# A change to a kernel

A Trainium2 kernel in Tile. Each change is traced through the code before it is run; then its result is given, and at the end why.

## The inputs

From the reference program:

~~~python
D_MODEL = 1024
BATCH = 1
SEQ = 1024
DEPTH = 1
GRID_W = 64
CTX_LEN = 256
FF_HALF = 2816
F_GROUPS = 4
F_GROUP_DIM = 128
F_WIDTH = F_GROUPS * F_GROUP_DIM
M_HEADS = 4
M_HEAD_DIM = 256
M_WIDTH = M_HEADS * M_HEAD_DIM
CONV_K = 3
CHUNK = 128
N_ADA = 9
EPS = 1e-6
COL_F = 0
COL_Q = COL_F + F_WIDTH
COL_K = COL_Q + M_WIDTH
COL_V = COL_K + M_WIDTH
COL_O = COL_V + M_WIDTH
COL_GATES = COL_O + M_WIDTH
COL_BR = COL_GATES + 4 * M_HEADS
IN_WIDTH = COL_BR + 2 * D_MODEL
kernel_name = "hybrid_fourier_mlstm_dit_layer"
_drawn_inputs = setup_inputs
def setup_inputs(seed: int = 0) -> dict:
    key = jax.random.key(seed)
    ks = jax.random.split(key, 20)
    nrm = lambda k, shape, s: jax.random.normal(k, shape, jnp.float32) * s
    D = D_MODEL
    b_in = nrm(ks[10], (DEPTH, IN_WIDTH), 0.02)
    f_bias = jnp.linspace(3.0, 6.0, M_HEADS, dtype=jnp.float32)
    b_in = b_in.at[:, COL_GATES + M_HEADS:COL_GATES + 2 * M_HEADS].add(f_bias)
    b_in = b_in.at[:, COL_GATES + 3 * M_HEADS:COL_GATES + 4 * M_HEADS].add(f_bias)
    return {
        "x": nrm(ks[0], (BATCH, SEQ, D), 1.0),
        "c": nrm(ks[1], (BATCH, D), 1.0),
        "ctx": nrm(ks[2], (BATCH, CTX_LEN, D), 1.0),
        "c_ctx": nrm(ks[3], (D,), 1.0),
        "w_ada": nrm(ks[4], (DEPTH, D, N_ADA * D), D ** -0.5),
        "b_ada": nrm(ks[5], (DEPTH, N_ADA * D), 0.02),
        "norm_g": 1.0 + nrm(ks[6], (DEPTH, 6, D), 0.05),
        "w13_a": nrm(ks[7], (DEPTH, D, 2 * FF_HALF), D ** -0.5),
        "w2_a": nrm(ks[8], (DEPTH, FF_HALF, D), FF_HALF ** -0.5),
        "w_in": nrm(ks[9], (DEPTH, D, IN_WIDTH), D ** -0.5),
        "b_in": b_in,
        "conv_w": nrm(ks[11], (DEPTH, CONV_K, 2 * M_WIDTH), CONV_K ** -0.5),
        "conv_b": nrm(ks[12], (DEPTH, 2 * M_WIDTH), 0.02),
        "head_g": 1.0 + nrm(ks[13], (DEPTH, M_WIDTH), 0.05),
        "w_four": nrm(ks[14], (DEPTH, F_WIDTH, D), F_WIDTH ** -0.5),
        "w_mproj": nrm(ks[15], (DEPTH, M_WIDTH, D), M_WIDTH ** -0.5),
        "w_out": nrm(ks[16], (DEPTH, D, D), D ** -0.5),
        "w13_b": nrm(ks[17], (DEPTH, D, 2 * FF_HALF), D ** -0.5),
        "w2_b": nrm(ks[18], (DEPTH, FF_HALF, D), FF_HALF ** -0.5),
    }
def setup_inputs(seed=0):
    import zlib
    import numpy as np
    out = dict(_drawn_inputs(seed))
    spreads = {}
    factors = {'ctx': 3.633, 'conv_b': 8.0, 'head_g': 3.81}
    for name, (base, spread) in spreads.items():
        noise = np.random.default_rng([zlib.crc32(name.encode()), seed]).standard_normal(out[name].shape)
        drawn = base * np.exp(spread * noise) if base else spread * noise
        out[name] = __import__('jax').numpy.asarray(drawn.astype(out[name].dtype))
    for name, factor in factors.items():
        out[name] = (out[name] * factor).astype(out[name].dtype)
    return out
~~~

## The kernel

This version passes the check below. Parts that the changes do not touch are left out, as marked.

~~~python
import math
from collections import deque
from contextlib import ExitStack
import numpy as np
import concourse.bass as bass
import concourse.tile as tile
from concourse import mybir
F32 = mybir.dt.float32
F32R = mybir.dt.float32r
AF = mybir.ActivationFunctionType
ALU = mybir.AluOpType
P = 128
D = 1024
ND = D // P
SEQ = 1024
CTX = 256
TB = 512
NB = SEQ // TB
FF = 2816
NF = FF // P
HEADS = 4
DH = 256
NCH = SEQ // P
NCC = CTX // P
EPS = 1e-6
C_Q, C_K, C_V, C_O, C_G, C_BR = 512, 1536, 2560, 3584, 4608, 4624
SLOT = 514
NEG = -1.0e30
class Kernel:
    def __init__(self, tc, es, a, out):
        self.tc, self.nc, self.a, self.out = tc, tc.nc, a, out
        pool = lambda name, **kw: es.enter_context(tc.tile_pool(name=name, bufs=1, **kw))
        self.sb = pool("sb")
        self.ps = pool("ps", space=bass.MemoryType.PSUM)
        self.dr = pool("dr", space=bass.MemoryType.DRAM)
        self.n = 0
        self.bg = deque()
        self.ahead = deque()
        self.rate = 1.0
        self.credit = 0.0
    def tick(self, part):
        self.credit = min(self.credit + self.rate * part, 8.0)
        while self.bg and self.credit >= 1.0:
            try:
                next(self.bg[0])
                self.credit -= 1.0
            except StopIteration:
                self.bg.popleft()
    def drain(self):
        while self.bg:
            for _ in self.bg.popleft():
                pass
    def later(self, *gens, rate=1.0):
        self.bg.extend(gens)
        self.rate = rate
    def name(self, s):
        self.n += 1
        return f"{s}_{self.n}"
    def const(self, shape, name, dt=F32):
        return self.sb.tile(shape, dt, tag=name, name=name)
    SLOTS = {"u": 16, "g": 36, "st": 4, "m": 4, "o": 8, "t": 3, "b": 2, "rb": 2, "acc": 1, "ld": 2, "wa": 2}
    def slot(self, tag, dt=F32, shape=None):
        t = self.sb.tile([P, SLOT], dt, tag=tag, bufs=self.SLOTS[tag], name=self.name(tag))
        return t if shape is None else t[:, :shape]
    def s512(self, tag, dt=F32):
        return self.slot(tag, dt)[:, :TB]
    def mm(self):
        return self.ps.tile([P, TB], F32, tag="mm", bufs=4, name=self.name("mm"))
    def aux(self, tag="aux"):
        return self.ps.tile([P, TB], F32, tag=tag, bufs=2, name=self.name(tag))
    def gslot(self, f):
        return self.s512("g" if f < 18 else "st" if f < 20 else "m", F32R)
    def scratch(self, shape, name):
        return self.dr.tile(shape, F32, tag=name, name=name)
    def small(self, shape, name, bufs=2, dt=F32):
        return self.sb.tile(shape, dt, tag=name, bufs=bufs, name=self.name(name))
    def wload(self, srcs):
        raw = self.sb.tile([P, 1024], F32, tag="wr", bufs=3, name=self.name("wr"))
        a = srcs[0].shape[1]
        o = 0
        for x in srcs:
            b = x.shape[2]
            self.nc.sync.dma_start(raw[:, : a * sum(y.shape[2] for y in srcs)].rearrange(
                "p (a b) -> p a b", a=a)[:, :, o : o + b], x)
            o += b
        return raw
    def wunit(self, src):
        nc = self.nc
        srcs = src if isinstance(src, list) else [src]
        a = srcs[0].shape[1]
        bs = [x.shape[2] for x in srcs]
        raw = self.ahead.popleft() if self.ahead else self.wload(srcs)
        hi = self.sb.tile([P, 1024], F32R, tag="wh", bufs=3, name=self.name("wh"))
        lo = self.sb.tile([P, 1024], F32R, tag="wl", bufs=3, name=self.name("wl"))
        rv, hv, lv = (t[:, : a * sum(bs)].rearrange("p (a b) -> p a b", a=a) for t in (raw, hi, lo))
        nc.scalar.copy(hv, rv)
        nc.vector.tensor_tensor(lv, rv, hv.bitcast(F32), op=ALU.subtract)
        return hv, lv
    def split_act(self, hi, lo, src):
        self.nc.scalar.copy(hi, src)
        self.nc.vector.tensor_tensor(lo, src, hi.bitcast(F32), op=ALU.subtract)
    def mm3(self, out, st, mv, first, last):
        sh, sl = st
        mh, ml = mv
        mul = self.nc.tensor.matmul
        mul(out, sh, mh, start=first, stop=False)
        mul(out, sh, ml, start=False, stop=False)
        mul(out, sl, mh, start=False, stop=last)
    def setup(self):
        nc, a = self.nc, self.a
        self.ident = self.const([P, P], "ident")
# ... lines 112 to 121 left out
        nc.gpsimd.memset(self.mhalf, -0.5)
        def rows(parts, n, name, eng):
            t = self.s512("ld")
            r0 = 0
# ... lines 126 to 150 left out
        self.prm = rows(
            [flat(a["conv_w"][0]), a["conv_b"][0], a["head_g"][0], b[C_Q:C_V], b[C_O:C_G], b[C_BR:]],
            112, "cc", nc.gpsimd)
# ... lines 154 to 214 left out
    def ada_cols(self, row, streams, ch, hf):
        nc = self.nc
        pc = self.aux()
        for d in range(4):
            nc.tensor.transpose(pc[:, 2 * d : 2 * d + 2], row[:2, d * P : (d + 1) * P], self.ident[:2, :2])
        j = slice(ch * 8 + hf * 4, ch * 8 + hf * 4 + 4)
        pv = pc[:, :8].rearrange("p (d s) -> p d s", s=2)
        for s in streams:
            nc.vector.tensor_tensor(self.ada[s][:, j], pv[:, :, s], self.b_ada[:, j], op=ALU.add)
    def pre(self, s, i, halves=(0, 1)):
        nc = self.nc
        key = ("pre", s, i)
        if key not in self.sgl:
            self.sgl[key] = self.const([P, ND], f"pre{s}{i}")
        t = self.sgl[key]
        ada, g = self.ada[s], self.norm_g
        o, n = 4 * halves[0], 4 * len(halves)
        nc.vector.scalar_tensor_tensor(
            t[:, o : o + n], ada[:, (3 * i + 1) * 8 + o : (3 * i + 1) * 8 + o + n], 1.0,
            g[:, 2 * i * 8 + o : 2 * i * 8 + o + n], op0=ALU.add, op1=ALU.mult)
        return t, ada[:, 3 * i * 8 : 3 * i * 8 + 8]
    def post(self, s, i):
        nc = self.nc
        t = self.const([P, ND], f"post{s}{i}")
        nc.vector.scalar_tensor_tensor(
            t, self.ada[s][:, (3 * i + 2) * 8 : (3 * i + 3) * 8], 1.0 if i == 1 else 0.5,
            self.norm_g[:, (2 * i + 1) * 8 : (2 * i + 2) * 8], op0=ALU.mult, op1=ALU.mult)
        return t
    def rstd_of(self, ssq, n, width, name=None):
        nc = self.nc
        t = self.small([P, 16], "rs_t", bufs=4)
        nc.vector.tensor_scalar(t[:, :n], ssq, 1.0 / width, EPS, op0=ALU.mult, op1=ALU.add)
        r = self.const([P, n], name) if name else self.small([P, 16], "rs_r", bufs=4)[:, :n]
        nc.gpsimd.tensor_tensor(r, t[:, :n], self.mhalf[:, :n], op=ALU.pow)
        return r
    def rows_bcast(self, rstd, n):
        pt = self.aux()
        for j in range(n):
            self.nc.tensor.matmul(pt[:, j * P : (j + 1) * P], rstd[:, j : j + 1].to_broadcast([P, P]), self.ident,
                                  start=True, stop=True)
        return pt[:, : n * P]
    def sumsq(self, tiles, T, out, name=None):
        nc = self.nc
        acc = self.slot("acc")[:, :T]
        for d in range(ND):
            if d == 0:
                nc.scalar.activation(acc, tiles[d], AF.Square)
            else:
                sq = self.slot("b")[:, :T]
                nc.scalar.activation(sq, tiles[d], AF.Square)
                nc.vector.tensor_tensor(acc, acc, sq, op=ALU.add)
            yield
        n = T // P
        pt = self.aux()
        for j in range(n):
            nc.tensor.matmul(pt[:, j : j + 1], acc[:, j * P : (j + 1) * P], self.ones, start=True, stop=True)
        out.append(self.rstd_of(pt[:, :n], n, D, name))
    def load_x(self, src, T, name, out, keep=False):
        nc = self.nc
        n = T // P
        xT = self.scratch([D, T], f"xT_{name}")
        ssq = self.small([P, 16], "x_ssq")
        tiles = [self.slot("o")[:, :T] for _ in range(ND)] if keep else []
        for j0 in range(0, n, 2):
            xs = {}
            for j in range(2):
                for hf in range(2):
                    x = xs[j, hf] = self.s512("g" if keep else "o")
                    r = (j0 + j) * P
                    nc.sync.dma_start(x, src[r : r + P, hf * TB : (hf + 1) * TB])
                    junk = self.s512("b")
                    q = 2 * (j0 + j) + hf
                    nc.scalar.activation(junk, x, AF.Square, accum_out=ssq[:, q : q + 1])
                yield
            for d0 in range(0, ND, 2):
                pt = self.aux("qc" if d0 % 4 else "aux")
                for i in range(2):
                    for j in range(2):
                        o = i * 256 + j * P
                        c = ((d0 + i) % 4) * P
                        nc.tensor.transpose(pt[:, o : o + P], xs[j, d0 // 4][:, c : c + P], self.ident)
                pv = pt.rearrange("p (i t) -> p i t", i=2)
                tok = slice(j0 * P, (j0 + 2) * P)
                if keep:
                    for i in range(2):
                        nc.scalar.copy(tiles[d0 + i][:, tok], pv[:, i, :])
                else:
                    o = self.s512("o")
                    nc.scalar.copy(o, pt)
                    nc.gpsimd.dma_start(xT[d0 * P : (d0 + 2) * P, tok].rearrange("(i p) t -> p i t", p=P),
                                        o.rearrange("p (i t) -> p i t", i=2))
                yield
        tot = self.small([P, 16], "x_tot")
        sv = ssq[:, : 2 * n].rearrange("p (j h) -> p j h", h=2)
        nc.vector.tensor_tensor(tot[:, :n], sv[:, :, 0], sv[:, :, 1], op=ALU.add)
        out += [xT, self.rstd_of(tot[:, :n], n, D, f"rx_{name}"), tiles]
    def spill(self, scr, tiles):
        for d, t in enumerate(tiles):
            self.nc.sync.dma_start(scr[d * P : (d + 1) * P, :], t)
            yield
    def prenorm(self, tiles, rstd, T, s, i, u, stages=None):
        nc = self.nc
        hi, lo = u
        pt = self.rows_bcast(rstd[0], T // P)
        rb = self.slot("rb")[:, :T]
        nc.scalar.copy(rb, pt)
        if stages is None:
            sc, sh = self.pre(s, i)
        for d in range(ND):
            if stages is not None and d % 4 == 0:
                hf = next(stages)
                sc, sh = self.pre(s, i, (hf,))
# ... lines 327 to 333 left out
    def reload(self, scr, T, c0=0):
        def f(d):
            t = self.slot("ld")[:, :T]
            self.nc.gpsimd.dma_start(t, scr[d * P : (d + 1) * P, c0 : c0 + T])
            return t
        return f
    def new_u(self, tag="u"):
        hs = [self.s512(tag, F32R) for _ in range(ND)]
        ls = [self.s512(tag, F32R) for _ in range(ND)]
        return hs, ls
    def ffn_in(self, w13, uh, ul):
# ... lines 345 to 347 left out
        for f in range(NF):
            ab = []
            for col in (f * P, FF + f * P):
                ww = self.wunit(w[:, :, col : col + P])
                pt = self.mm()
                for k in range(ND):
                    self.tick(1 / 8)
                    self.mm3(pt, (ww[0][:, k, :], ww[1][:, k, :]), (uh[k], ul[k]), k == 0, k == ND - 1)
                ab.append(pt)
            sil = self.s512("t")
            nc.scalar.activation(sil, ab[0], AF.Silu)
            nc.vector.tensor_tensor(sil, ab[1], sil, op=ALU.mult)
            gh, gl = self.gslot(f), self.gslot(f)
            self.split_act(gh, gl, sil)
            g.append((gh, gl))
        return g
    def proj_out(self, w2, g):
# ... lines 365 to 367 left out
        for dp in range(ND // 2):
# ... lines 369 to 372 left out
                    k = k0 + kk
                    self.tick(1 / 4)
                    for j in range(2):
                        c = slice(j * P, (j + 1) * P)
                        self.mm3(pd[j], (wh[:, kk, c], wl[:, kk, c]), g[k], k == 0, k == nk - 1)
            for j in range(2):
                o = self.s512("o")
                self.nc.scalar.copy(o, pd[j])
                res.append(o)
        return res
    def gain(self, s, i):
        if ("post", s, i) not in self.sgl:
            self.sgl["post", s, i] = self.post(s, i)
        return self.sgl["post", s, i]
    def residual(self, o, T, s, i, base, scr=None, c0=0, r=None, name=None):
        nc = self.nc
        q = []
        yield from self.sumsq(o, T, q)
        sg = self.gain(s, i)
        pt = self.rows_bcast(q[0], T // P)
        rb = self.slot("rb")[:, :T]
        nc.scalar.copy(rb, pt)
        for d in range(ND):
            b = base(d)
            yield
            nc.vector.tensor_tensor(o[d], o[d], rb, op=ALU.mult)
            nc.vector.scalar_tensor_tensor(o[d], o[d], sg[:, d : d + 1], b, op0=ALU.mult, op1=ALU.add)
            if scr is not None:
                nc.gpsimd.dma_start(scr[d * P : (d + 1) * P, c0 : c0 + T], o[d])
        if r is not None:
            yield from self.sumsq(o, T, r, name)
    def ffn_ctx_in(self, w13, uh, ul):
        nc = self.nc
        w = w13.rearrange("(k p) c -> p k c", p=P)
        g = []
        for c in range(6):
            wid = 512 if c < 5 else 256
            if c < 5:
                halves = [[self.mm(), self.mm()], [self.mm(), self.mm()]]
            else:
                halves = [[self.mm(), self.mm()]]
            for k0 in range(0, ND, 2):
                cols = [h * FF + c * 512 for h in range(2)]
                wk = w[:, k0 : k0 + 2, :]
                if c < 5:
                    units = [wk[:, :, o : o + 512] for o in cols]
                else:
                    units = [[wk[:, :, o : o + 256] for o in cols]]
                for h, src in enumerate(units):
                    ww = self.wunit(src)
                    for kk in range(2):
                        k = k0 + kk
                        self.tick(1 / 2)
                        for tt in range(2):
                            s = slice(tt * P, (tt + 1) * P)
                            self.mm3(halves[h][tt], (uh[k][:, s], ul[k][:, s]), (ww[0][:, kk, :], ww[1][:, kk, :]),
                                     k == 0, k == ND - 1)
            gt = []
            for tt in range(2):
                pa = halves[0][tt][:, :wid]
                pb = halves[1][tt][:, :wid] if c < 5 else halves[0][tt][:, 256:512]
                sil = self.s512("t")
                nc.scalar.activation(sil[:, :wid], pa, AF.Silu)
                nc.vector.tensor_tensor(sil[:, :wid], pb, sil[:, :wid], op=ALU.mult)
                gt.append(sil)
            for f2 in range(wid // 256):
                pt = self.aux()
                for i in range(2):
                    for tt in range(2):
                        o = i * 256 + tt * P
                        s = (2 * f2 + i) * P
                        nc.tensor.transpose(pt[:, o : o + P], gt[tt][:, s : s + P], self.ident)
                tag = "uuuuggssmmw"[len(g) // 2]
                tag = {"u": "u", "g": "g", "s": "st", "m": "m", "w": "wa"}[tag]
                gh, gl = self.s512(tag, F32R), self.s512(tag, F32R)
                self.split_act(gh, gl, pt)
                for i in range(2):
                    g.append((gh[:, i * 256 : (i + 1) * 256], gl[:, i * 256 : (i + 1) * 256]))
        return g
    def ffn_ctx_out(self, w2, g):
        nc = self.nc
        w = w2.rearrange("(k p) c -> p k c", p=P)
        pd = [[self.mm(), self.mm()], [self.mm(), self.mm()]]
        for k in range(NF):
            wh, wl = self.wunit(w[:, k : k + 1, :])
            self.tick(1)
            for tt in range(2):
                s = slice(tt * P, (tt + 1) * P)
                for h in range(2):
                    c = slice(h * TB, (h + 1) * TB)
                    self.mm3(pd[tt][h], (g[k][0][:, s], g[k][1][:, s]), (wh[:, 0, c], wl[:, 0, c]),
                             k == 0, k == NF - 1)
        ssq = self.small([P, 16], "x_ssq")
        os = []
        for tt in range(2):
            for h in range(2):
                o = self.s512("o")
                nc.vector.tensor_copy(o, pd[tt][h])
                junk = self.s512("b")
                nc.scalar.activation(junk, o, AF.Square, accum_out=ssq[:, 2 * tt + h : 2 * tt + h + 1])
                os.append(o)
        return os, ssq
    def ctx_residual(self, os, ssq, base, scr, r):
        nc = self.nc
        tot = self.small([P, 16], "x_tot")
        sv = ssq[:, :4].rearrange("p (j h) -> p j h", h=2)
        nc.vector.tensor_tensor(tot[:, :2], sv[:, :, 0], sv[:, :, 1], op=ALU.add)
        rstd = self.rstd_of(tot[:, :2], 2, D)
        for tt in range(2):
            for h in range(2):
                nc.vector.tensor_scalar_mul(os[2 * tt + h], os[2 * tt + h], rstd[:, tt : tt + 1])
            yield
        sg = self.gain(1, 0)
        res = []
        for d in range(ND):
            pt = self.aux()
            for tt in range(2):
                c = (d % 4) * P
                nc.tensor.transpose(pt[:, tt * P : (tt + 1) * P], os[2 * tt + d // 4][:, c : c + P], self.ident)
            b = base(d)
            yield
            o = self.slot("o")[:, :CTX]
            nc.vector.scalar_tensor_tensor(o, pt[:, :CTX], sg[:, d : d + 1], b, op0=ALU.mult, op1=ALU.add)
            nc.gpsimd.dma_start(scr[d * P : (d + 1) * P, :], o)
            res.append(o)
        yield from self.sumsq(res, CTX, r, "rc1")
    def conv(self, xs, T, ct, out):
        nc = self.nc
        w = lambda i: self.cv[:, i, ct : ct + 1]
        t = self.slot("t")[:, :T]
        nc.vector.tensor_scalar(t, xs[:, 1 : T + 1], w(1), w(3), op0=ALU.mult, op1=ALU.add)
        nc.vector.scalar_tensor_tensor(t, xs[:, 0:T], w(0), t, op0=ALU.mult, op1=ALU.add)
        nc.vector.scalar_tensor_tensor(t, xs[:, 2 : T + 2], w(2), t, op0=ALU.mult, op1=ALU.add)
        th = self.slot("t")[:, :T]
        nc.scalar.activation(th, t, AF.Tanh, scale=1.0 if ct < 8 else 16.0)
        nc.vector.scalar_tensor_tensor(out, th, 1.0, t, op0=ALU.add, op1=ALU.mult)
    def tok_major(self, wcol, stat, ntt, sinks):
        w = self.a["w_in"][0].rearrange("(k p) c -> p k c", p=P)
        ps = [self.mm() for _ in range(ntt)]
        for k0 in range(0, ND, 2):
            ww = self.wunit(w[:, k0 : k0 + 2, wcol : wcol + 512])
            for kk in range(2):
                k = k0 + kk
                self.tick(1 / 2)
                for tt in range(ntt):
                    self.mm3(ps[tt], stat(k, tt), (ww[0][:, kk, :], ww[1][:, kk, :]), k == 0, k == ND - 1)
        for tt in range(ntt):
            sinks(tt, ps[tt])
    def bias_row(self, col, tag="rb"):
        t = self.s512(tag)
        self.nc.gpsimd.dma_start(t, self.a["b_in"][0][col : col + 512].unsqueeze(0).to_broadcast([P, 512]))
        return t
    def v_sink(self, v, nchunk, base, brow):
        nc = self.nc
        def sink(tt, pt):
            c = base + tt
            for i in range(2):
                t = v[i][c // 2][:, (c % 2) * 257 : (c % 2) * 257 + 257]
                nc.vector.tensor_tensor(t[:, :256], pt[:, i * 256 : (i + 1) * 256], brow[:, i * 256 : (i + 1) * 256],
                                        op=ALU.add)
                nc.gpsimd.memset(t[:, 256:257], 1.0)
        return sink
    def gate_weights(self):
        nc = self.nc
        raw = self.sb.tile([P, 1024], F32, tag="wr", bufs=3, name=self.name("wr"))
        hi = self.sb.tile([P, 1024], F32R, tag="wh", bufs=3, name=self.name("wh"))
        lo = self.sb.tile([P, 1024], F32R, tag="wl", bufs=3, name=self.name("wl"))
# ... lines 540 to 549 left out
    def gate_rows(self, psums, T, m0, full, nm):
        nc = self.nc
        R = 36
        n = T // P
        NC = n * len(psums)
# ... lines 555 to 562 left out
        for hb, ps in enumerate(psums):
# ... lines 564 to 606 left out
        mo = self.const([R, 1], f"mo_{nm}")
# ... lines 608 to 615 left out
        db = self.const([P, 8, NC], f"db_{nm}")
        nc.gpsimd.dma_start(db, ds.unsqueeze(0).to_broadcast([P, 8, NC]))
        nq = 4 if full else 1
        cols = self.const([P, nq, NC, 8], f"cols_{nm}")
        for hb, (b, r, cm, e) in enumerate(halves):
            v3 = lambda t: t.rearrange("p (c t) -> p c t", t=P)
            bc = lambda t: t[:, hb * n : (hb + 1) * n].unsqueeze(2).to_broadcast([R, n, P])
            qs = []
            wk = r
            nc.vector.tensor_tensor(v3(wk), v3(r), bc(ml), op=ALU.subtract)
            nc.scalar.activation(wk, wk, AF.Exp)
            qs.append(wk)
            if full:
                M = cm
# ... lines 630 to 635 left out
                qs += [e, b, M]
            for q, t in enumerate(qs):
                pt = self.aux()
                for j in range(n):
                    nc.tensor.transpose(pt[:, j * R : (j + 1) * R], t[:, j * P : (j + 1) * P], self.ident[:R, :R])
                pv = pt[:, : n * R].rearrange("p (c r) -> p c r", r=R)
                for i, c in enumerate((0, 32)):
                    nc.vector.tensor_copy(cols[:, q, hb * n : (hb + 1) * n, i * 4 : i * 4 + 4], pv[:, :, c : c + 4])
        return cols, rs, db, mo
    def state_keys(self, ktok, wk):
        kw = self.small([P, DH], "kw")
        self.nc.scalar.activation(kw, ktok, AF.Copy, scale=wk)
        return kw
    def state_step(self, kw, vaug, dec, C, new):
        nc = self.nc
        for i in range(2):
            pt = self.aux()
            nc.tensor.matmul(pt[:, :257], kw[:, i * P : (i + 1) * P], vaug, start=True, stop=True)
            s = slice(i * 257, (i + 1) * 257)
            if C is None:
                nc.vector.tensor_copy(new[:, s], pt[:, :257])
            else:
                nc.vector.scalar_tensor_tensor(new[:, s], C[:, s], dec, pt[:, :257], op0=ALU.mult, op1=ALU.add)
    def ctx_project(self, u):
        nc = self.nc
        uh, ul = u
        stat = lambda k, tt: (uh[k][:, tt * P : (tt + 1) * P], ul[k][:, tt * P : (tt + 1) * P])
        gw = self.gate_weights()
        pg = self.mm()
        for k in range(ND):
            self.mm3(pg[:100, :CTX], (gw[0][:, k, :], gw[1][:, k, :]), (uh[k], ul[k]), k == 0, k == ND - 1)
        gates = self.gate_rows([pg], CTX, None, False, "c")
        kt = [self.slot("u") for _ in range(HEADS)]
        va = [self.slot("o") for _ in range(HEADS)]
        for c in range(2):
            raw = [None, None]
            def sink(tt, pt):
                raw[tt] = self.s512("u")
                nc.scalar.copy(raw[tt], pt)
            self.tok_major(C_K + c * 512, stat, 2, sink)
            for f in range(4):
                ct = 4 * c + f
                pt = self.aux()
                for tt in range(2):
                    nc.tensor.transpose(pt[:, tt * P : (tt + 1) * P], raw[tt][:, f * P : (f + 1) * P], self.ident)
                xs = self.slot("wa")
                nc.gpsimd.memset(xs[:, 0:1], 0.0)
                nc.gpsimd.memset(xs[:, CTX + 1 : CTX + 2], 0.0)
                nc.scalar.activation(xs[:, 1 : CTX + 1], pt[:, :CTX], AF.Identity, bias=self.prm[:, 80 + ct : 81 + ct])
                kf = self.slot("ld")[:, :CTX]
                self.conv(xs, CTX, 8 + ct, kf)
                pt = self.aux()
                for tt in range(2):
                    nc.tensor.transpose(pt[:, tt * P : (tt + 1) * P], kf[:, tt * P : (tt + 1) * P], self.ident)
                h, i = ct // 2, ct % 2
                dst = kt[h][:, :512].rearrange("p (c d) -> p c d", c=2)[:, :, i * P : (i + 1) * P]
                nc.vector.tensor_copy(dst, pt[:, :256].rearrange("p (c d) -> p c d", c=2))
        for c in range(2):
            br = self.bias_row(C_V + c * 512)
            self.tok_major(C_V + c * 512, stat, 2, self.v_sink([[va[2 * c]], [va[2 * c + 1]]], 2, 0, br))
        cols, rs, db, mo = gates
        self.cst = self.scratch([HEADS * 2, P, SLOT], "cst")
        for h in range(HEADS):
            for d in range(2):
                C = None
                i = d * 4 + h
                for c in ((0, 1), (1, 0))[d]:
                    N = C if C is not None else self.slot("st")
                    kw = self.state_keys(kt[h][:, c * 256 : (c + 1) * 256], cols[:, 0, c, i : i + 1])
                    self.state_step(kw, va[h][:, c * 257 : (c + 1) * 257], db[:, i, c : c + 1], C, N)
                    C = N
                nc.gpsimd.dma_start(self.cst[h * 2 + d], C)
        self.m0 = mo
    def feat_major(self, col, u2, sink):
        w = self.a["w_in"][0].rearrange("(k p) c -> p k c", p=P)
        ww = self.wunit(w[:, :, col : col + P])
        ps = [self.mm() for _ in range(NB)]
        for b in range(NB):
            for k in range(ND):
                self.tick(1 / 16)
                self.mm3(ps[b], (ww[0][:, k, :], ww[1][:, k, :]), (u2[b][0][k], u2[b][1][k]), k == 0, k == ND - 1)
        sink(ps)
    def gate_proj(self, col, pc, scr, r, u2):
        nc = self.nc
        def sink(ps):
            for b in range(NB):
                t = self.s512("b")
                nc.scalar.activation(t, ps[b], AF.Tanh, bias=self.hp[:, pc : pc + 1], scale=0.5)
                nc.gpsimd.dma_start(scr[r * P : (r + 1) * P, b * TB : (b + 1) * TB], t)
        self.feat_major(col, u2, sink)
    def qk_proj(self, ct, u2):
        nc = self.nc
        outs = [self.s512("u") for _ in range(NB)]
        def sink(ps):
            xs = [self.slot("wa") for _ in range(NB)]
            bias = self.prm[:, 72 + ct : 73 + ct]
            ev = lambda o, i: nc.scalar.activation(o, i, AF.Identity, bias=bias)
            nc.gpsimd.memset(xs[0][:, 0:1], 0.0)
            nc.gpsimd.memset(xs[1][:, TB + 1 : TB + 2], 0.0)
            ev(xs[0][:, 1 : TB + 1], ps[0])
            ev(xs[1][:, 1 : TB + 1], ps[1])
            nc.vector.tensor_copy(xs[1][:, 0:1], xs[0][:, TB : TB + 1])
            nc.vector.tensor_copy(xs[0][:, TB + 1 : TB + 2], xs[1][:, 1:2])
            for b in range(NB):
                self.conv(xs[b], TB, ct, outs[b])
        self.feat_major(C_Q + ct * P, u2, sink)
        return outs
    def mlstm_head(self, h, q, k, v, gates):
        nc = self.nc
        cols, rs, db, _ = gates
        at = lambda t, i, c: t[i][c // 4][:, (c % 4) * P : (c % 4 + 1) * P]
        col = lambda qn, c, d: cols[:, qn, c, d * 4 + h : d * 4 + h + 1]
        col2 = lambda qn, c: cols[:, qn, c, :].rearrange("p (d h) -> p d h", d=2)[:, :, h]
        st = []
        for d in range(2):
            t = self.slot("st")
            nc.sync.dma_start(t, self.cst[h * 2 + d])
            st.append(t)
        ktok = [None] * 4
        kt = lambda c: ktok[c // 2][:, (c % 2) * 256 : (c % 2) * 256 + 256]
        va = lambda c: v[c // 2][:, (c % 2) * 257 : (c % 2) * 257 + 257]
        def tokens(c):
            if ktok[c // 2] is None:
                ktok[c // 2] = self.slot("g")
            pt = self.aux()
            for i in range(2):
                nc.tensor.transpose(pt[:, i * P : (i + 1) * P], at(k, i, c), self.ident)
            nc.scalar.copy(kt(c), pt[:, :256])
        Cf = st[0]
        Cb = {NCH - 1: st[1]}
        kw = {}
# ... lines 767 to 779 left out
        def weights(c):
            A, B = self.s512("m"), self.s512("m")
            W = A[:, :256].rearrange("p (d s) -> p d s", d=2)
            SW = A[:, 256:512].rearrange("p (d s) -> p d s", d=2)
# ... lines 784 to 789 left out
            S = self.aux()
# ... lines 791 to 818 left out
            work[c] = A, B, den
        def turn(c):
            A, B, den = work[c]
            pt = self.aux()
            nc.tensor.transpose(pt[:, :P], B[:, :P], self.ident)
            nc.scalar.copy(B[:, P : 2 * P], pt[:, :P])
        def values(c):
            A, B, den = work[c]
            hh = B[:, 256:512]
            pv = self.aux()
            nc.tensor.matmul(pv[:, :DH], B[:, P : 2 * P], va(c)[:, :DH], start=True, stop=True)
            nc.vector.tensor_tensor(hh, pv[:, :DH], hh, op=ALU.add)
            nc.scalar.activation(A[:, :DH], hh, AF.Square, accum_out=den[:, 10:11])
            rstd = self.rstd_of(den[:, 10:11], 1, DH)
            nc.vector.tensor_scalar_mul(hh, hh, rstd)
        def store(c):
            A, B, den = work.pop(c)
            hh = B[:, 256:512]
            pt = self.aux()
            for i in range(2):
                nc.tensor.transpose(pt[:, i * P : (i + 1) * P], hh[:, i * P : (i + 1) * P], self.ident)
            hT = B[:, :256].rearrange("p (i t) -> p i t", i=2)
            for i in range(2):
                j = 64 + 2 * h + i
                nc.scalar.activation(hT[:, i, :], pt[:, i * P : (i + 1) * P], AF.Copy, scale=self.hp[:, j : j + 1])
            dst = self.hn[h * DH : (h + 1) * DH, c * P : (c + 1) * P].rearrange("(i p) t -> p i t", p=P)
            nc.gpsimd.dma_start(dst, hT)
        while q[1] is None:
            yield
        kw[0] = self.state_keys(kt(0), col(0, 0, 0))
        for c in range(NCH + 1):
            if c < NCH:
                weights(c)
                yield
                turn(c)
            if c > 0:
                store(c - 1)
            yield
            if c < NCH:
                values(c)
                if c + 1 < NCH - 1:
                    kw[c + 1] = self.state_keys(kt(c + 1), col(0, c + 1, 0))
                yield
    def fourier_cols(self, u2):
        nc = self.nc
        kc = self.s512("m")
        nc.sync.dma_start(kc[:, :256], self.a["dft64"])
        self.z1 = [self.scratch([SEQ, 512], f"z1_{i}") for i in range(2)]
        br = self.bias_row(0, "st")
        for b in range(NB):
            def sink(tt, pt):
                z = self.s512("t")
                nc.vector.tensor_tensor(z, pt, br, op=ALU.add)
                for i in range(2):
                    po = self.aux()
                    nc.tensor.matmul(po, kc[:, i * P : (i + 1) * P], z, start=True, stop=True)
                    o = self.s512("t")
                    nc.scalar.copy(o, po)
                    r0 = b * TB + tt * P
                    nc.gpsimd.dma_start(self.z1[i][r0 : r0 + P, :], o)
            self.tok_major(0, lambda k, tt: (u2[b][0][k][:, tt * P : (tt + 1) * P], u2[b][1][k][:, tt * P : (tt + 1) * P]),
                           4, sink)
    def fourier_rest(self):
        nc = self.nc
        kr, kh = self.s512("rb"), self.s512("rb")
        nc.sync.dma_start(kr, self.a["dft16"])
        nc.sync.dma_start(kh[:, :256], self.a["dft128"])
        self.yf = self.scratch([4, P, 8, P], "yf")
        for j in range(8):
            zz = []
            for i in range(2):
                t = self.s512("ld")
                nc.sync.dma_start(t, self.z1[i].rearrange("(r c) h -> r c h", c=64)[:, j * 8 : (j + 1) * 8, :])
                zz.append(t)
            Y = [self.s512("acc"), self.s512("b")]
            for g2 in range(2):
                pt = self.mm()
                for gg in range(2):
                    g = 2 * g2 + gg
                    for i in range(2):
                        nc.tensor.matmul(pt[:, gg * 256 : (gg + 1) * 256], zz[i][:, g * P : (g + 1) * P],
                                         kr[:, i * 256 : (i + 1) * 256], start=i == 0, stop=i == 1)
                pv = pt.rearrange("p (g i t) -> p g i t", g=2, i=2)
                for i in range(2):
                    dst = Y[i].rearrange("p (g t) -> p g t", g=4)[:, 2 * g2 : 2 * g2 + 2, :]
                    (nc.scalar.copy if i else nc.vector.tensor_copy)(dst, pv[:, :, i, :])
            pt = self.mm()
            for i in range(2):
                nc.tensor.matmul(pt, kh[:, i * P : (i + 1) * P], Y[i], start=i == 0, stop=i == 1)
            o = self.s512("b")
            nc.scalar.copy(o, pt)
            nc.gpsimd.dma_start(self.yf[:, :, j, :].rearrange("g p t -> p g t"), o.rearrange("p (g t) -> p g t", g=4))
    def merge(self, b):
# ... lines 912 to 914 left out
        for g in range(4):
            t = self.s512("ld")
            src = self.yf[g].rearrange("p j (r c) -> p j r c", c=8)[:, :, b * 8 : (b + 1) * 8, :]
            nc.gpsimd.dma_start(t.rearrange("p (j r c) -> p j r c", j=8, r=8), src)
            tv = t.rearrange("p (j r c) -> p r j c", j=8, r=8)
            h, l = self.s512("g", F32R), self.s512("g", F32R)
            v = lambda x: x.rearrange("p (r j c) -> p r j c", r=8, j=8)
            nc.scalar.copy(v(h), tv)
            nc.vector.tensor_tensor(v(l), tv, v(h).bitcast(F32), op=ALU.subtract)
            yf.append((h, l))
        for d in range(ND):
            rows = slice(d * P, (d + 1) * P)
            t, o = self.s512("ld"), self.s512("wa")
            nc.gpsimd.dma_start(t, self.hn[rows, c0 : c0 + TB])
            nc.gpsimd.dma_start(o, self.th_o[rows, c0 : c0 + TB])
# ... lines 930 to 961 left out
    def store_out(self, hs, b):
        nc = self.nc
        for j in range(TB // P):
            for hf in range(2):
                pt = self.aux()
                for i in range(4):
                    nc.tensor.transpose(pt[:, i * P : (i + 1) * P], hs[hf * 4 + i][:, j * P : (j + 1) * P], self.ident)
                o = self.s512("t")
                (nc.scalar.copy if hf else nc.vector.tensor_copy)(o, pt)
                r = b * TB + j * P
                nc.gpsimd.dma_start(self.out[0, r : r + P, hf * TB : (hf + 1) * TB], o)
                yield
    def to_tokens(self, scr, b, dst):
        nc = self.nc
        for d in range(ND):
# ... lines 977 to 1064 left out
        def enter(b):
            u2.append(self.new_u("g"))
            yield from self.prenorm(self.reload(self.h1, TB, b * TB), r1[b], TB, 0, 1, u2[b])
        self.later(enter(0), enter(1), rate=1.0)
# ... lines 1069 to 1071 left out
        self.later(self.ctx_residual(os, ssq, self.reload(xc[0], CTX), self.h1c, rc1), rate=2.0)
# ... lines 1073 to 1082 left out
        self.later(self.prenorm(self.reload(self.h1c, CTX), rc1, CTX, 1, 1, uc), rate=2.0)
# ... lines 1084 to 1086 left out
        gates = self.gate_rows(pg, TB, self.m0, True, "l")
# ... lines 1088 to 1137 left out
_INS = ["x", "c", "ctx", "c_ctx", "w_ada", "b_ada", "norm_g", "w13_a", "w2_a", "w_in", "b_in", "conv_w", "conv_b",
        "head_g", "w_four", "w_mproj", "w_out", "w13_b", "w2_b"]
def constants():
    def cs(n):
        i = np.arange(n)
        ph = 2.0 * np.pi * ((i[:, None] * i[None, :]) % n) / n
        return np.cos(ph), np.sin(ph)
# ... lines 1145 to 1157 left out
def emit(tc, a, out):
    with ExitStack() as es:
        k = Kernel(tc, es, a, out)
        k.run()
        return k
def kernel(**inputs):
# ... lines 1164 to 1169 left out
    for n, x in host.items():
        arrays[f"in_{n}_dram"] = x
        a[n] = nc.dram_tensor(f"in_{n}_dram", x.shape, mybir.dt.from_np(x.dtype), kind="ExternalInput").ap()
    out = nc.dram_tensor("out_0_dram", (1, SEQ, D), F32, kind="ExternalOutput").ap()
# ... lines 1174 to 1178 left out
~~~

## The check

Each version is built for the chip and then run in the instruction-level simulator with its race detector on. The run must end, and the outputs must be finite and agree with the reference within bounds. A version can fail by a data race, a semaphore race, a deadlock, NaN or inf, wrong values, a read of memory that it has not written, or a refusal by the build. The simulator fills memory that was never written with NaN and refuses most reads of bytes that still belong to an earlier tile. Tile gives a tile its slot at its first write; tiles of one tag take their slots in the order in which the code first writes them, while other ready work may be reordered; a deadlock over slots is found when the kernel is built. The race detector takes semaphore waits and drains, with what follows from them, as order. Queue order serves between TensorE's matmuls and transposes, except in the row-tile case below; on another engine it does not order a compute instruction's write after an earlier compute instruction's read, whatever the distance. It also counts as data races, when nothing orders them, two engines on one PSUM bank and 32-partition quadrant, reads included; two matmuls from different row tiles of one tiling mode into one bank and quadrant; and two Pool instructions in which different Q7 cores both read or both write the same 16 partitions, the cores being counted from each operand's start partition. A wait on an engine's compute instruction covers its earlier compute instructions. Most reads of SBUF or PSUM bytes last written under another tensor's name are refused, padding included.

## Change 1, to the kernel above

~~~diff
--- before.py
+++ after.py
@@ -36,9 +36,19 @@
         self.n = 0
         self.bg = deque()
         self.ahead = deque()
+        self.deferred = deque()
         self.rate = 1.0
         self.credit = 0.0
+    def defer(self, fn, parts=1.0):
+        self.deferred.append([parts, fn])
+    def flush(self):
+        while self.deferred:
+            self.deferred.popleft()[1]()
     def tick(self, part):
+        for d in self.deferred:
+            d[0] -= part
+        while self.deferred and self.deferred[0][0] <= 0:
+            self.deferred.popleft()[1]()
         self.credit = min(self.credit + self.rate * part, 8.0)
         while self.bg and self.credit >= 1.0:
             try:
@@ -47,9 +57,11 @@
             except StopIteration:
                 self.bg.popleft()
     def drain(self):
+        self.flush()
         while self.bg:
             for _ in self.bg.popleft():
                 pass
+            self.flush()
     def later(self, *gens, rate=1.0):
         self.bg.extend(gens)
         self.rate = rate
@@ -269,6 +281,7 @@
         for j in range(n):
             nc.tensor.matmul(pt[:, j : j + 1], acc[:, j * P : (j + 1) * P], self.ones, start=True, stop=True)
         out.append(self.rstd_of(pt[:, :n], n, D, name))
+        yield
     def load_x(self, src, T, name, out, keep=False):
         nc = self.nc
         n = T // P
@@ -388,6 +401,8 @@
         nc = self.nc
         q = []
         yield from self.sumsq(o, T, q)
+        yield
+        yield
         sg = self.gain(s, i)
         pt = self.rows_bcast(q[0], T // P)
         rb = self.slot("rb")[:, :T]
@@ -435,20 +450,22 @@
                 nc.scalar.activation(sil[:, :wid], pa, AF.Silu)
                 nc.vector.tensor_tensor(sil[:, :wid], pb, sil[:, :wid], op=ALU.mult)
                 gt.append(sil)
-            for f2 in range(wid // 256):
-                pt = self.aux()
-                for i in range(2):
-                    for tt in range(2):
-                        o = i * 256 + tt * P
-                        s = (2 * f2 + i) * P
-                        nc.tensor.transpose(pt[:, o : o + P], gt[tt][:, s : s + P], self.ident)
-                tag = "uuuuggssmmw"[len(g) // 2]
-                tag = {"u": "u", "g": "g", "s": "st", "m": "m", "w": "wa"}[tag]
-                gh, gl = self.s512(tag, F32R), self.s512(tag, F32R)
-                self.split_act(gh, gl, pt)
-                for i in range(2):
-                    g.append((gh[:, i * 256 : (i + 1) * 256], gl[:, i * 256 : (i + 1) * 256]))
+            self.defer(lambda gt=gt, n=wid // 256: self.ctx_turn(gt, n, g))
         return g
+    def ctx_turn(self, gt, n, g):
+        nc = self.nc
+        for f2 in range(n):
+            pt = self.aux()
+            for i in range(2):
+                for tt in range(2):
+                    o = i * 256 + tt * P
+                    s = (2 * f2 + i) * P
+                    nc.tensor.transpose(pt[:, o : o + P], gt[tt][:, s : s + P], self.ident)
+            tag = {"u": "u", "g": "g", "s": "st", "m": "m", "w": "wa"}["uuuuggssmmw"[len(g) // 2]]
+            gh, gl = self.s512(tag, F32R), self.s512(tag, F32R)
+            self.split_act(gh, gl, pt)
+            for i in range(2):
+                g.append((gh[:, i * 256 : (i + 1) * 256], gl[:, i * 256 : (i + 1) * 256]))
     def ffn_ctx_out(self, w2, g):
         nc = self.nc
         w = w2.rearrange("(k p) c -> p k c", p=P)
@@ -482,6 +499,7 @@
             for h in range(2):
                 nc.vector.tensor_scalar_mul(os[2 * tt + h], os[2 * tt + h], rstd[:, tt : tt + 1])
             yield
+        yield
         sg = self.gain(1, 0)
         res = []
         for d in range(ND):
@@ -667,45 +685,58 @@
         gates = self.gate_rows([pg], CTX, None, False, "c")
         kt = [self.slot("u") for _ in range(HEADS)]
         va = [self.slot("o") for _ in range(HEADS)]
+        def key_in(f, c, raw):
+            ct = 4 * c + f
+            pt = self.aux()
+            for tt in range(2):
+                nc.tensor.transpose(pt[:, tt * P : (tt + 1) * P], raw[tt][:, f * P : (f + 1) * P], self.ident)
+            xs = self.slot("wa")
+            nc.gpsimd.memset(xs[:, 0:1], 0.0)
+            nc.gpsimd.memset(xs[:, CTX + 1 : CTX + 2], 0.0)
+            nc.scalar.activation(xs[:, 1 : CTX + 1], pt[:, :CTX], AF.Identity, bias=self.prm[:, 80 + ct : 81 + ct])
+            kf = self.slot("ld")[:, :CTX]
+            self.conv(xs, CTX, 8 + ct, kf)
+            self.defer(lambda: key_out(ct, kf), 2.0)
+        def key_out(ct, kf):
+            pt = self.aux()
+            for tt in range(2):
+                nc.tensor.transpose(pt[:, tt * P : (tt + 1) * P], kf[:, tt * P : (tt + 1) * P], self.ident)
+            h, i = ct // 2, ct % 2
+            dst = kt[h][:, :512].rearrange("p (c d) -> p c d", c=2)[:, :, i * P : (i + 1) * P]
+            nc.vector.tensor_copy(dst, pt[:, :256].rearrange("p (c d) -> p c d", c=2))
         for c in range(2):
             raw = [None, None]
-            def sink(tt, pt):
+            def sink(tt, pt, raw=raw):
                 raw[tt] = self.s512("u")
                 nc.scalar.copy(raw[tt], pt)
             self.tok_major(C_K + c * 512, stat, 2, sink)
             for f in range(4):
-                ct = 4 * c + f
-                pt = self.aux()
-                for tt in range(2):
-                    nc.tensor.transpose(pt[:, tt * P : (tt + 1) * P], raw[tt][:, f * P : (f + 1) * P], self.ident)
-                xs = self.slot("wa")
-                nc.gpsimd.memset(xs[:, 0:1], 0.0)
-                nc.gpsimd.memset(xs[:, CTX + 1 : CTX + 2], 0.0)
-                nc.scalar.activation(xs[:, 1 : CTX + 1], pt[:, :CTX], AF.Identity, bias=self.prm[:, 80 + ct : 81 + ct])
-                kf = self.slot("ld")[:, :CTX]
-                self.conv(xs, CTX, 8 + ct, kf)
-                pt = self.aux()
-                for tt in range(2):
-                    nc.tensor.transpose(pt[:, tt * P : (tt + 1) * P], kf[:, tt * P : (tt + 1) * P], self.ident)
-                h, i = ct // 2, ct % 2
-                dst = kt[h][:, :512].rearrange("p (c d) -> p c d", c=2)[:, :, i * P : (i + 1) * P]
-                nc.vector.tensor_copy(dst, pt[:, :256].rearrange("p (c d) -> p c d", c=2))
+                self.defer(lambda f=f, c=c, raw=raw: key_in(f, c, raw), 0.5 + f)
         for c in range(2):
             br = self.bias_row(C_V + c * 512)
             self.tok_major(C_V + c * 512, stat, 2, self.v_sink([[va[2 * c]], [va[2 * c + 1]]], 2, 0, br))
+        self.cst = self.scratch([HEADS * 2, P, SLOT], "cst")
+        self.m0 = gates[3]
+        self.later(self.ctx_states(kt, va, gates), rate=3.0)
+    def ctx_states(self, kt, va, gates):
+        nc = self.nc
         cols, rs, db, mo = gates
-        self.cst = self.scratch([HEADS * 2, P, SLOT], "cst")
-        for h in range(HEADS):
-            for d in range(2):
-                C = None
-                i = d * 4 + h
-                for c in ((0, 1), (1, 0))[d]:
-                    N = C if C is not None else self.slot("st")
-                    kw = self.state_keys(kt[h][:, c * 256 : (c + 1) * 256], cols[:, 0, c, i : i + 1])
-                    self.state_step(kw, va[h][:, c * 257 : (c + 1) * 257], db[:, i, c : c + 1], C, N)
-                    C = N
+        todo = [(h, d, c) for h in range(HEADS) for d in range(2) for c in ((0, 1), (1, 0))[d]]
+        keys = lambda h, d, c: self.state_keys(kt[h][:, c * 256 : (c + 1) * 256],
+                                               cols[:, 0, c, d * 4 + h : d * 4 + h + 1])
+        kw = deque([keys(*todo[0])])
+        C = None
+        for n, (h, d, c) in enumerate(todo):
+            i = d * 4 + h
+            if n + 1 < len(todo):
+                kw.append(keys(*todo[n + 1]))
+            N = self.slot("st") if n % 2 == 0 else C
+            self.state_step(kw.popleft(), va[h][:, c * 257 : (c + 1) * 257], db[:, i, c : c + 1],
+                            C if n % 2 else None, N)
+            C = N
+            if n % 2:
                 nc.gpsimd.dma_start(self.cst[h * 2 + d], C)
-        self.m0 = mo
+            yield
     def feat_major(self, col, u2, sink):
         w = self.a["w_in"][0].rearrange("(k p) c -> p k c", p=P)
         ww = self.wunit(w[:, :, col : col + P])
@@ -869,12 +900,13 @@
             def sink(tt, pt):
                 z = self.s512("t")
                 nc.vector.tensor_tensor(z, pt, br, op=ALU.add)
+                self.defer(lambda z=z, r0=b * TB + tt * P: turn(z, r0), 0.5 + 0.5 * tt)
+            def turn(z, r0):
                 for i in range(2):
                     po = self.aux()
                     nc.tensor.matmul(po, kc[:, i * P : (i + 1) * P], z, start=True, stop=True)
                     o = self.s512("t")
                     nc.scalar.copy(o, po)
-                    r0 = b * TB + tt * P
                     nc.gpsimd.dma_start(self.z1[i][r0 : r0 + P, :], o)
             self.tok_major(0, lambda k, tt: (u2[b][0][k][:, tt * P : (tt + 1) * P], u2[b][1][k][:, tt * P : (tt + 1) * P]),
                            4, sink)
~~~

### Trace

1. Hunks in order.
 - `__init__`, `defer`, `flush`, `tick`, `drain`: a FIFO `deferred` of `[parts, fn]`, counted down by `tick`.
 - `sumsq`, `residual`, `ctx_residual`: extra `yield`s only.
 - `ffn_ctx_in`/`ctx_turn`: transposes of the two `sil` tiles (tag "t", 3 slots) move behind a deferral of 1.0; PSUM tag "aux" (2), destinations u/g/st/m/wa.
 - `ctx_project`: `key_in` (aux, "wa" 2, "t" 3, "ld" 2) and `key_out` (aux, `kt` in "u") are deferred.
 - `ctx_states`: the state recurrence becomes a background generator ("kw" 2, "st" 4, aux, DRAM `cst`).
 - `fourier_cols`: `sink` writes `z` (tag "t") and defers `turn`, which uses two "aux" tiles and two more "t" tiles.

2. The queue itself. `defer(self, fn, parts=1.0)` appends `[parts, fn]`; `tick` subtracts from `d[0]` and calls `[1]()`. The calls `self.defer(lambda: key_out(ct, kf), 2.0)` match that argument order. The subtraction loop ends before any callback appends, so the deque does not change under iteration. Only the head is tested, so a due entry waits behind an undue one.

3. `ctx_turn`: does a `sil` of the next `c` need a slot that an undone transpose holds? `gt` holds two of the three "t" slots. The next column block makes 8 units of 2 ticks of 1/2 (4 units for `c = 5`) before its first `sil`. The 1.0 runs out on the second tick, so the transposes are traced before the new `sil` tiles. For `c = 5` the entry is left over: `g` then holds 20 pairs, and `ffn_ctx_out` reads `g[20]` at `k = 20`, after `self.tick(1)` at `k = 0` has run it. `n=wid // 256` and `gt=gt` are bound as defaults. The order holds.

4. `key_in`/`key_out`: four `kf` tiles share two "ld" slots. After the first `tok_major`, the entries are due at 0.5, 1.5, 2.5 and 3.5; the next `tok_major` ticks 8 times by 0.5.
 - Tick 1: `key_in` 0, appending `key_out` 0 at the tail with 2.0.
 - Tick 3: `key_in` 1. Tick 5: `key_in` 2, while `key_out` 0 is still behind `key_in` 3.
 - Tick 7: `key_in` 3, then `key_out` 0 and 1, both due.
 So `kf` 2 is first written in code before `key_out` 0 has read `kf` 0. Is that a cycle? The first write of `kf` 2 is the last line of `conv`. It waits for `kf` 0, read by the `key_out` 0 transposes. Those need an "aux" tile. The earlier "aux" tiles of `key_in` 2 and 3 are emptied by the activations into `xs`. `xs` 3 needs a "wa" slot, which is freed by `xs` 0 and 1, already consumed. The copy out of `key_out` 0 goes to `kt[0]`, not to "ld" or "t". Nothing there needs `kf` 2, so `key_out` 0 can be scheduled ahead, `kf` 0 is released, and `key_out` 1 likewise releases `kf` 1. In the printed lines this unwinds, though it leans on reordering.

5. `ctx_states`: `kw` holds at most two tiles: `kw[0]` and `kw[1]` before step 0, then `kw[2]` after step 0 has popped its tile; at `n = 15` none is appended. Even `n` takes a new "st" slot and odd `n` reuses `C`, which is stored to `cst[h * 2 + d]`. `self.m0 = gates[3]` is the same `mo`. Where `run` drains this generator before `mlstm_head` reads `cst` is left out, so nothing is concluded about it.

6. `fourier_cols`: how many "t" tiles are live before any is released? `tok_major` ends with `for tt in range(ntt): sinks(tt, ps[tt])`, with `ntt = 4` and no `tick` inside that loop. Each `sink` does `z = self.s512("t")`, writes it by `tensor_tensor`, and only defers the reader. For `b = 0` the first writes of tag "t" in code order are therefore z0, z1, z2, z3, and afterwards, from `turn` 0, o00 and o01. `SLOTS` gives "t" 3 slots. Before the change the order was z0, o00, o01, z1, and so on.

7. Does the scheduler's freedom rescue the fourth `z`? z0, z1, z2 take the three slots. z3 must wait for a release. The readers of z0 are the two matmuls of `turn` 0 into `po`, which use "aux" with `bufs=2`. Both are ready as soon as z0 is written and "aux" is free, so they may go ahead of z3. After both, z0 is released and z3 takes its slot, because z3 precedes o00 in the tag's order.

8. State then: "t" is held by z1, z2, z3; "aux" is held by po00 and po01.
 - po00 is released only after `nc.scalar.copy(o, po)` into o00.
 - o00 needs a "t" slot, hence the release of z1, z2 or z3.
 - z1 is released only after the matmuls of `turn` 1, which need "aux" tiles po10 and po11.
 - Those need po00 and po01 released, which needs o00.
 The cycle closes. `turn` 2 and `turn` 3 come later in "aux" order, and tile order within a tag is fixed, so they cannot step in front. Would another "aux" tile from the background between the turns help? It only occupies "aux" further, and it frees no "t" slot. If "aux" is busy at the start, po00 and po01 merely come later, with the same state.

9. Can a tick before the fourth sink break it? The first `turn` has `0.5 + 0.5 * tt` = 0.5 and can run only at the next `tick`, inside the `tok_major` of `b = 1`, or in a flush. All four sinks of `b = 0` are traced by then. The same shape recurs for `b = 1`. The result does not depend on engine timing.

10. Other places, briefly. The matmul of `z` by `kc` keeps its operands and memories; `r0` and `z` are bound as defaults; `turn` is defined before any deferred call. The extra `yield`s alter pacing only.

11. Weighing. Step 4 is tight but unwinds; step 5 rests partly on unseen lines. Steps 6 to 8 give a circular wait between three "t" slots and two "aux" slots on every schedule allowed by in-order first writes, provided the left-out `run` calls `fourier_cols`, whose `z1` is read by `fourier_rest`. Slot cycles are found when the kernel is built, ahead of any simulated race or value. The forecast is a deadlock over slots in `fourier_cols`.

Verdict before the run: it deadlocks (chance of passing: 4 in 100).

### Result

The version deadlocked.

~~~text
DeadlockException: Deadlock detected!
Tile gr0_1788_8717 (needed by I-8723, InstMemset from kernel.py::577) is waiting for a slot of tag 'gr0' of pool 'sb' (bufs=1); all of that tag's slots are held by gr0_1658_8168.
Tile gr1_1789_8718 (needed by I-8724, InstMemset from kernel.py::577) is waiting for a slot of tag 'gr1' of pool 'sb' (bufs=1); all of that tag's slots are held by gr1_1659_8169.
Tile gr2_1790_8719 (needed by I-8725, InstMemset from kernel.py::577) is waiting for a slot of tag 'gr2' of pool 'sb' (bufs=1); all of that tag's slots are held by gr2_1660_8170.
Tile gr3_1791_8720 (needed by I-8726, InstMemset from kernel.py::577) is waiting for a slot of tag 'gr3' of pool 'sb' (bufs=1); all of that tag's slots are held by gr3_1661_8171.
Tile gr4_1792_8721 (needed by I-8727, InstMemset from kernel.py::577) is waiting for a slot of tag 'gr4' of pool 'sb' (bufs=1); all of that tag's slots are held by gr4_1662_8172.
Tile wa_1716_8395 (needed by I-8396, InstMemset from kernel.py::694) is waiting for a slot of tag 'wa' of pool 'sb' (bufs=2); all of that tag's slots are held by wa_1700_8329, wa_1708_8362.
Tile ld_1621_8035 (needed by I-8036, InstDMACopy from kernel.py::350) is waiting for a slot of tag 'ld' of pool 'sb' (bufs=2); all of that tag's slots are held by ld_1614_7993, ld_1619_8017.
Tile t_1585_7857 (needed by I-7858, InstTensorCopy from kernel.py::909) is waiting for a slot of tag 't' of pool 'sb' (bufs=3); all of that tag's slots are held by t_1574_7839, t_1575_7841, t_1576_7843.
Tile aux_1589_7880 (needed by I-7881, InstMatmult from kernel.py::907) is waiting for a slot of tag 'aux' of pool 'ps' (bufs=2); all of that tag's slots are held by aux_1584_7855, aux_1586_7860.
Tile wr_1686_8278 (needed by I-8279, InstDMACopy from kernel.py::95) is waiting for a slot of tag 'wr' of pool 'sb' (bufs=3); all of that tag's slots are held by wr_1653_8131, wr_1680_8242, wr_1683_8260.
[cut]
~~~

## Trying a fix

Steps 6 to 8 found this: `t_1574` to `t_1576` are the waiting `z` tiles, `t_1585` is `o` at line 909, and `aux_1584` and `aux_1586` stay full. A repair must keep `z` off tag "t"; "st" and "m" each have three slots besides `br` and `kc`.

~~~diff
--- before.py
+++ after.py
@@ -899,5 +899,5 @@
         for b in range(NB):
             def sink(tt, pt):
-                z = self.s512("t")
+                z = self.s512("st" if tt < 2 else "m")
                 nc.vector.tensor_tensor(z, pt, br, op=ALU.add)
                 self.defer(lambda z=z, r0=b * TB + tt * P: turn(z, r0), 0.5 + 0.5 * tt)
~~~

In the printed lines, two `z` in each of "st" and "m" beside `br` and `kc` make three of four slots, and the `z` tiles do not block `o`, which cycles through "t" by its store. No space is added. The risks are left-out lines that hold "st" or "m" tiles then, and the two "ld" slots shared by four `kf`, which step 4 unwinds only by reordering, as well as a fault in `ctx_states` hidden so far. Chance of passing: 73 in 100.

The patched version passed the check.

The pass confirms that `z` on "st" and "m" removes the wait between "t" and "aux", and that the left-out lines cause no new deadlock over "st" or "m", which the try could only name as a risk. It cures the fault for the check; the patched version was not run on a chip. No deferral is given up: `z` only changes its tags. The try says that a repair must keep `z` off tag "t", which is too strict: `o` under another tag with a free slot would break the same cycle. The two "ld" slots for four `kf` needed no mending.

## Why change 1 failed

The statement of the check gives the rule: a tile gets its slot at its first write, and tiles of one tag are first written in code order. Before the change each `sink` ran its two matmuls and copies inline, so "t" was written z0, o00, o01, z1, and each `z` was read before the next one was written.

On a chip. The build stops while the instructions are being ordered, so no program exists and nothing reaches a chip.

The trace in hindsight. Steps 6 to 8 decided it, with step 9, which places all four sinks of `b = 0` before the first `turn`.

Step 11 rested on the left-out `run` for the call of `fourier_cols`; the message settles that the call is made. Step 4 was not settled by the first build, which stopped with a deadlock reported; the patched version builds and passes with `key_in` and `key_out` unchanged, so the reordering that step 4 leans on is available. Step 5 left open where `run` drains `ctx_states`; the right values of the patched version bear out that `cst` is written before it is read.

To carry over. When a consumer is deferred past later producers of its input's tag, write out the new first-write order of each tag and count the producers that precede the first consumer's own output tile against the slots of that tag and of the PSUM tag between them.
